# A change to a kernel

A Trainium2 kernel in raw Bass. Each change is traced through the code before it is run; then its result is given, and at the end why.

## The inputs

From the reference program:

~~~python
D_MODEL = 1024
BATCH = 1
SEQ = 256
DEPTH = 2
N_META = 16
CHUNK = 128
PAD = CHUNK - N_META
EPS = 1e-6
NEG_INF = -1e30
D_FF = 2816
FOX_HEADS = 8
FOX_DIM = 64
FOX_W = FOX_HEADS * FOX_DIM
GDN_HEADS = 4
GDN_DK = 128
GDN_DV = 128
GDN_CONV = 4
GDN_QKW = GDN_HEADS * GDN_DK
GDN_VW = GDN_HEADS * GDN_DV
GDN_QKV = 2 * GDN_QKW + GDN_VW
HYB_SIZES = (FOX_W, FOX_W, FOX_W, FOX_HEADS, GDN_QKV, GDN_HEADS, GDN_HEADS, GDN_VW)
HYB_IN = 3 * FOX_W + FOX_HEADS + GDN_QKV + 2 * GDN_HEADS + GDN_VW
MIX_W = FOX_W + GDN_VW
RWKV_HEAD = 64
RWKV_HEADS = D_MODEL // RWKV_HEAD
RWKV_DECAY_LORA = 64
RWKV_A_LORA = 64
RWKV_GATE_LORA = 160
RWKV_GN_EPS = 64e-5
_first_inputs = first_inputs
_narrow_inputs = first_inputs
ATTN_HEADS = 8
HEAD_DIM = 64
ATTN_W = ATTN_HEADS * 2 * HEAD_DIM
Q_BLOCK = 128
LRU_W = D_MODEL
LRU_BLOCKS = 8
LRU_BW = LRU_W // LRU_BLOCKS
LRU_C = 8.0
CONV_W = 4
N_BRANCH = 2
IN_COLS = 3 * ATTN_W + 2 * LRU_W + N_BRANCH * D_MODEL
PEER_HEADS = 8
N_KEYS = 128
def setup_inputs(seed=0):
    out = dict(first_inputs(seed))
    for name, value in second_inputs(seed + 1).items():
        if name != "x":
            out[name + "_2"] = value
    return out
def setup_inputs(seed=0):
    import zlib
    import numpy as np
    out = dict(_drawn_inputs(seed))
    spreads = {}
    factors = {'lambda_qk_2': 3.553,
     'subln_g_2': 29.877,
     'conv_b_2': 6.587,
     'gate_a_b_2': 23.674,
     'gate_x_b_2': 22.879}
    for name, (base, spread) in spreads.items():
        noise = np.random.default_rng([zlib.crc32(name.encode()), seed]).standard_normal(out[name].shape)
        drawn = base * np.exp(spread * noise) if base else spread * noise
        out[name] = __import__('jax').numpy.asarray(drawn.astype(out[name].dtype))
    for name, factor in factors.items():
        out[name] = (out[name] * factor).astype(out[name].dtype)
    return out
~~~

## The kernel

This version passes the check below. Parts that the changes do not touch are left out, as marked.

~~~python
import itertools
import math
from collections import namedtuple
from contextlib import ExitStack, contextmanager
import numpy as np
import concourse.bass as bass
from concourse import mybir
F32 = mybir.dt.float32
U32 = mybir.dt.uint32
ALU = mybir.AluOpType
ACT = mybir.ActivationFunctionType
AX = mybir.AxisListType.X
P = 128
D = 1024
KD = D // P
SEQ = 256
META = 16
T = SEQ + META
FF = 2816
KF = FF // P
EPS = 1e-6
FOX_H, FOX_D = 8, 64
GDN_H, GDN_D = 4, 128
CONV = 4
RWKV_H, RWKV_N = 16, 64
RWKV_PAIRS = RWKV_H // 2
GN_EPS = 64e-5
C = 64
# ... lines 29 to 34 stand in the diff
SLOT = REGION // 2
def named(**items):
    return namedtuple("Named", items)(**items)
def columns(spec):
    at, out = 0, {}
    for name, n in spec:
        out[name] = (at, n)
        at += n
    return out, at
VEC, NV = columns([
# ... lines 45 to 49 left out
CONST, NCONST = columns([
    ("ident", P), ("ones", P), ("spread_one", KD * P), ("pick_one", 2 * KD - 1),
    ("ones64", P), ("levels", LEVELS * C), ("strict", C), ("incl", C),
    ("causal", P), ("eye64", C), ("sign", 1), ("reset", TP), ("reset_all", TP), ("sel", FOX_H * P), ("sel_g64", GDN_H * C),
    ("spread_two", KD * P), ("pick_two", 4 * KD - 2),
])
NKEPT = CONST["ones64"][0]
def constant(cst, name, rows=slice(None), first=0, n=None):
    kept, early = cst
    at, wide = CONST[name]
    at, wide = at + first, wide if n is None else n
    return kept[rows, at:at + wide] if at < NKEPT else early[rows, at - NKEPT:at - NKEPT + wide]
def constants():
    c = np.zeros((P, NCONST), np.float32)
    def put(name, rows, value):
        at, n = CONST[name]
# ... lines 66 to 71 left out
    level = [(j >> (l + 1) == i >> (l + 1)) & ((i >> l) % 2 == 1) & ((j >> l) % 2 == 0) for l in range(LEVELS)]
# ... lines 73 to 86 left out
    for name, first, heads, wide, value in (("sel", ROW_F, FOX_H, P, -8.0), ("sel_g64", ROW_A, GDN_H, C, 1.0),
                                            ("sel", ROW_A, GDN_H, P, 1.0), ("sel", ROW_B, GDN_H, P, 1.0),
                                            ("spread_one", 0, KD, P, 1.0), ("spread_two", 0, 2 * KD, P // 2, 1.0)):
        at, n = CONST[name]
# ... lines 91 to 93 left out
class Steps:
    def __init__(self, eng, sem):
        self.eng, self.sem, self.n, self.calls = eng, sem, 0, 0
# ... lines 97 to 102 left out
    def loop(self, count, per):
        base, calls = self.n, self.calls
        with self.eng.Fori(0, count) as i:
            self.n = base + i * per
            yield i
        assert self.calls - calls == per, (self.calls - calls, per)
        self.n = base + count * per
@contextmanager
def phase(nc, *names, shared=(), gathers=False):
    with ExitStack() as ctx:
        sems = {n: ctx.enter_context(nc.semaphore(n)) for n in ("act_step", "dve_step", "pool_step") + names}
        with nc.Block() as block:
            yield block, named(**sems)
        if gathers:
            nc.gpsimd.dma_reset()
            nc.all_engine_barrier()
        for s in (*sems.values(), *shared):
            nc.sync.sem_clear(s)
        nc.all_engine_barrier()
class Weights:
# ... lines 123 to 125 left out
    def slot(self, region, s, wide):
        at = region * REGION + s * SLOT
        return self.ring[:, at:at + wide]
    def first(self, eng, region, tile, wide):
# ... lines 130 to 136 left out
def vec(ctx_vec, name, first=0, n=None):
    at, wide = VEC[name]
# ... lines 139 to 162 left out
        mm = pe.matmul(out[0:rows, :], pick, src[:, m, :], start=(m == 0), stop=(m == tiles - 1))
# ... lines 164 to 183 left out
def first_block(nc, a, w, x, xn, norm, late_const, cst, vcs, psum, psum_all):
    def const(name, rows=slice(None), first=0, n=None):
        return constant(cst, name, rows, first, n)
    ones, ident, ones64 = const("ones"), const("ident"), const("ones64")
# ... lines 188 to 206 left out
    def ffn(g, n, cols, gain, side_loads=()):
        wide = cols.stop - cols.start
        with nc.sbuf_tensor(f"hidden_{n}", [P, KF, wide], F32) as hid, nc.sbuf_tensor(f"gate_{n}", [P, 2, wide], F32) as gate:
# ... lines 210 to 268 left out
    def blocks(groups):
        return [(slice(q, q + C), slice(g * C, (g + 1) * C)) for g in range(groups) for q in (0, C)]
    def hold(pe, S, *waits):
        for sem, value in waits:
            pe.wait_ge(sem, value)
        pe.sem_inc(S.held, 1)
    STREAMS = 2
    def stream_columns(groups, s):
        n = groups * C // STREAMS
        return slice(s * n, (s + 1) * n)
    def solve_pe(pe, S, c, groups, b, banks_of):
        def products(s, out, left, right, done):
            first = stream_columns(groups, s).start
            for g in range(groups // STREAMS):
                for q in (slice(0, C), slice(C, P)):
                    mm = pe.matmul(out[q, g * C:(g + 1) * C], left(q, slice(first + g * C, first + (g + 1) * C)),
                                   right(q, slice(first + g * C, first + (g + 1) * C)), start=True, stop=True)
            mm.then_inc(done, 1)
        X, XT, Y = (lambda t: lambda q, sl: t[q, sl])(b.X), (lambda t: lambda q, sl: t[q, sl])(b.XT), (lambda t: lambda q, sl: t[q, sl])(b.Y)
        for s in range(STREAMS):
            hold(pe, S, (S.xt_ready, c * LEVELS * STREAMS + s + 1))
            products(s, banks_of[s][2], XT, lambda q, sl: ident[q, q], S.x_product)
        for l in range(1, LEVELS):
            for s in range(STREAMS):
                hold(pe, S, (S.x_ready, (c * (LEVELS - 1) + l - 1) * STREAMS + s + 1))
                products(s, banks_of[s][0], lambda q, sl: b.NL[q, l, sl], X, S.y_product)
            for s in range(STREAMS):
                hold(pe, S, (S.y_ready, (c * (LEVELS - 1) + l - 1) * STREAMS + s + 1), (S.xt_ready, (c * LEVELS + l - 1) * STREAMS + s + 1))
                products(s, banks_of[s][1], Y, XT, S.xt_product)
                if l < LEVELS - 1:
                    products(s, banks_of[s][2], XT, Y, S.x_product)
    def solve_act(act, S, c, groups, b, banks_of):
        for l in range(1, LEVELS):
            for s in range(STREAMS):
                act.wait_ge(S.y_product, (c * (LEVELS - 1) + l - 1) * STREAMS + s + 1)
                act.activation(b.Y[:, stream_columns(groups, s)], banks_of[s][0], ACT.Copy).then_inc(S.y_ready, 1)
    def solve_dve(dve, S, step, c, groups, b, banks_of, beside=None):
        masks = const("levels").rearrange("p (l i) -> p l i", l=LEVELS)
        n3 = b.NT.rearrange("p (g i) -> p g i", g=groups)
        def level(l):
            return dve.tensor_tensor(b.NL[:, l, :].rearrange("p (g i) -> p g i", g=groups), n3,
                                     masks[:, l, :].unsqueeze(1).to_broadcast([P, groups, C]), ALU.mult)
        step(level(0))
        eye = const("eye64").unsqueeze(1).to_broadcast([P, groups // STREAMS, C])
        for s in range(STREAMS):
            cols = stream_columns(groups, s)
            dve.tensor_tensor(b.XT[:, cols].rearrange("p (g i) -> p g i", i=C), b.NL[:, 0, cols].rearrange("p (g i) -> p g i", i=C),
                              eye, ALU.add).then_inc(S.xt_ready, 1)
        for l in range(1, LEVELS):
            last = level(l)
        if beside is not None:
            beside()
        for s in range(STREAMS):
            dve.wait_ge(S.x_product, c * (LEVELS - 1) * STREAMS + s + 1)
            dve.tensor_copy(b.X[:, stream_columns(groups, s)], banks_of[s][2]).then_inc(S.x_ready, 1)
        for l in range(1, LEVELS):
            for s in range(STREAMS):
                cols = stream_columns(groups, s)
                dve.wait_ge(S.xt_product, (c * (LEVELS - 1) + l - 1) * STREAMS + s + 1)
                if l < LEVELS - 1:
                    dve.wait_ge(S.x_product, (c * (LEVELS - 1) + l) * STREAMS + s + 1)
                    dve.wait_ge(S.x_ready, (c * (LEVELS - 1) + l - 1) * STREAMS + s + 1)
                    dve.tensor_tensor(b.X[:, cols], b.X[:, cols], banks_of[s][2], ALU.add).then_inc(S.x_ready, 1)
                dve.wait_ge(S.xt_ready, (c * LEVELS + l - 1) * STREAMS + s + 1)
                dve.tensor_tensor(b.XT[:, cols], b.XT[:, cols], banks_of[s][1], ALU.add).then_inc(S.xt_ready, 1)
        dve.wait_ge(S.xt_ready, (c + 1) * LEVELS * STREAMS)
    SOLVE = ("held", "xt_ready", "x_ready", "y_ready", "y_product", "xt_product", "x_product")
    def solver_buffers(cx, groups, name, Y, NL=None):
        n = groups * C
        sb = lambda k, shape: cx.enter_context(nc.sbuf_tensor(f"{name}_{k}", shape, F32))
        return named(NT=sb("NT", [P, n])[:, :], NL=sb("NL", [P, LEVELS, n]) if NL is None else NL[:, 0:LEVELS * n].rearrange("p (l n) -> p l n", l=LEVELS), X=sb("X", [P, n]), XT=sb("XT", [P, n]), Y=Y[:, 0:n])
    def hybrid(g):
# ... lines 341 to 343 left out
        with ExitStack() as cx:
# ... lines 345 to 439 left out
            with ExitStack() as c2:
# ... lines 441 to 523 left out
                with ExitStack() as c4:
                    sb4 = lambda n, shape: c4.enter_context(nc.sbuf_tensor(n, shape, F32))
                    BLOCKS = NC * GDN_H // 2
# ... lines 527 to 554 left out
                    with phase(nc, *SOLVE, "negated", "decay_scores", "scores", "decays", "d_exp", "turned", "turned_in", "attn_ready", "r_product", "r_ready",
# ... lines 556 to 569 left out
                                step(dve.tensor_tensor(blocks3(dmat[:, :]), blocks3(dmat[:, :]), const("incl").unsqueeze(1).to_broadcast([P, BLOCKS, C]), ALU.mult))
# ... lines 571 to 614 left out
                        def _(act):
# ... lines 616 to 621 left out
                            def take_out(c):
                                act.wait_ge(S.o_product, c + 1)
                                act.activation(ot[:, pair(c), :], psum[c % 2][:, 0:2 * P].rearrange("p (g n) -> p g n", g=2), ACT.Copy).then_inc(S.o_read, 1)
# ... lines 625 to 637 left out
                        def _(pe):
# ... lines 639 to 646 left out
                            def products(kind, right):
                                for c in range(NC):
                                    for h, g_, q in heads:
                                        mm = pe.matmul(score_block(kind, 2 * c + g_)[q, :], gk[:, h, tokens(c)], right[:, h, tokens(c)], start=True, stop=True)
                                mm.then_inc(S.scores, 1)
# ... lines 652 to 676 left out
                            for c in range(NC):
                                before = state[:, c % 2, :, :]
# ... lines 679 to 707 left out
            with ExitStack() as c6:
# ... lines 709 to 713 left out
                scores = lambda u: psum_all[:, (u % 2) * 1024:(u % 2 + 1) * 1024].rearrange("p (j k) -> p j k", j=2)
                turned = lambda j, m: psum[4][:, (2 * j + m) * P:(2 * j + m + 1) * P] if m < 2 else psum[5][:, j * P:(j + 1) * P]
                with phase(nc, "forgets", "forgets_in", "biased", "fox_scores", "added", "shifted", "exps", "probs", "turned", "turned_in", "fox_out", "fox_read") as (block, S):
# ... lines 717 to 758 left out
                    def _(dve):
                        step = Steps(dve, S.dve_step)
                        def take_out(u):
                            hp, n = units[u]
                            t0, tn = TOK_TILES[n]
                            dve.wait_ge(S.fox_out, u + 1)
                            dve.tensor_copy(mixed[:, hp, t0:t0 + tn], psum[6 + u % 2][:, 0:tn]).then_inc(S.fox_read, 1)
# ... lines 766 to 772 left out
                        for u, (hp, n) in enumerate(units):
# ... lines 774 to 780 left out
                            if u >= 2:
                                dve.wait_ge(S.turned, u - 1)
# ... lines 783 to 792 left out
                            dve.tensor_tensor(s, s, st[0:tn, 2, :].unsqueeze(2).to_broadcast(wide), ALU.mult).then_inc(S.probs, 1)
# ... lines 794 to 796 left out
                    def _(act):
# ... lines 798 to 804 left out
                        for h in range(FOX_H):
                            act.wait_ge(S.forgets, h + 1)
                            act.activation(plain[:, h, :], psum[4 + h % 4][:, 0:T], ACT.Copy).then_inc(S.forgets_in, 1)
                        for u, (hp, n) in enumerate(units):
                            t0, tn = TOK_TILES[n]
                            exps(u)
                            act.wait_ge(S.turned, u + 1)
# ... lines 812 to 814 left out
                            last = act.activation(pt[:, :, 0:min(n + 1, 2), 0:tn], both[:, :, 0:min(n + 1, 2), 0:tn], ACT.Copy) if n else \
                                act.activation(pt[0:tn, :, 0, 0:tn], both[0:tn, :, 0, 0:tn], ACT.Copy)
                            if n == 2:
                                km = TOK_TILES[2][1]
                                last = act.activation(pt[0:km, :, 2, 0:tn], psum[5][0:km, 0:2 * P].rearrange("p (j t) -> p j t", j=2)[:, :, 0:tn], ACT.Copy)
                            last.then_inc(S.turned_in, 1)
            with phase(nc, *NEXT_NORM, "tile_ready", "bank_free", shared=w.landed[(g + 1) % 2]) as (block, S):
# ... lines 822 to 826 left out
                    gemm_pe(pe, w, (g + 1) % 2, KD // 2, 2, mixed, banks[0:4], S.tile_ready, S.bank_free)
                @block.scalar
                def _(act):
                    squares_act(act, S, S.bank_free, 4, whole)
                @block.vector
# ... lines 832 to 838 stand in the diff
        k, v, gate = flat(kept.k), flat(kept.v), flat(kept.gate)
        rows = lambda t, n: t.rearrange("p (k m) -> p k m", m=n)
        return named(w1=rows(v[:, 0:512], 64), g2=v[:, 512:1536], g2b=v[0:32, 1536:2560], a1=rows(k[:, 0:512], 64),
                     w2a2=rows(k[0:64, 512:2560], D), g1=rows(gate[:, 0:KD * 160], 160))
    def rwkv(g, kept, lora):
        banks = [b[:, 0:T] for b in psum]
        MU_R, MU_W, MU_K, MU_V, MU_A, MU_G = range(6)
# ... lines 846 to 852 stand in the diff
                mix_a, mix_b = sb("mix_a", [P, KD, T], c0), sb("mix_b", [P, KD, T], c0)
                hw = bonus[0:64, 0:2, :]
                temp = norm.squares
                hg = temp[:, 0, :], temp[0:32, 1, :]
                ring = norm.sums[:, :], norm.rs[:, :]
                DECAY_OUT, RATE_OUT, GATE_IN, GATE_OUT, KK_SUM, RK_SUM, SIDE = 2, 10, 18, 20, 28, 36, 36
                side_bank = lambda n: banks[4 + n % 4]
                with phase(nc, *NORM, "mixed_w", "mixed_a", "mixed_k", "mixed_g", "mixed_v", "mixed_r", "side", "side_read", "k_ready", "k_free",
# ... lines 861 to 868 left out
                    def _(pe):
# ... lines 870 to 872 left out
                        def project(which, m, src, mixed, ready):
                            region = (g + which) % 2
                            if m % 2 == 0:
                                pe.wait_ge(w.landed[region][m // 2 % 2], 16 * (which // 2 * 2 + m // 4 + 1))
# ... lines 877 to 882 left out
                        def sum_bonus(m):
# ... lines 884 to 888 left out
                            pe.matmul(side_bank(RK_SUM + m), ones64, bonus[:, m, :], start=True, stop=True).then_inc(S.rk_sums, 1)
# ... lines 890 to 896 left out
                        for which, first in enumerate((DECAY_OUT, RATE_OUT)):
                            for m in range(KD):
                                if m == 0:
                                    pe.wait_ge(S.side_read, which + 1)
                                side_free(first + m)
                                pe.matmul(side_bank(first + m), lora.w2a2[:, which, m * P:(m + 1) * P], hw[:, which, :], start=True, stop=True).then_inc(S.side, 1)
# ... lines 903 to 1018 left out
                    def _(act):
# ... lines 1020 to 1024 left out
                        for first, to, bias in ((DECAY_OUT, cum, "w0"), (RATE_OUT, a_, "a0")):
                            for m in range(KD):
                                act.wait_ge(S.side, first + m + 1)
                                act.activation(to[:, m, 0:T], side_bank(first + m), ACT.Sigmoid, bias=vec(vcs, bias, m, 1)).then_inc(S.side_read, 1)
# ... lines 1029 to 1035 left out
                        act.activation(decay_mid[:, :, :], decay_mid[:, :, :], ACT.Exp, scale=-FALL)
                        act.activation(decay_end[:, :, :], decay_end[:, :, :], ACT.Exp, scale=-FALL)
# ... lines 1038 to 1041 left out
                        for m in range(KD):
                            act.wait_ge(S.side, GATE_OUT + m + 1)
                            act.activation(gate[:, m, :], side_bank(GATE_OUT + m), ACT.Copy).then_inc(S.side_read, 1)
                        def square_key(m):
# ... lines 1046 to 1048 left out
                            act.activation(temp[:, m % 2, :], kk[:, m, 0:T], ACT.Square).then_inc(S.kk_squares, 1)
                        square_key(0)
                        act.wait_ge(S.grown_read, KD)
                        for m in range(KD):
                            act.wait_ge(S.v_ready, m + 1)
                            act.activation(v[:, m, 0:T], banks[m % 4], ACT.Copy).then_inc(S.v_free, 1)
# ... lines 1055 to 1058 left out
                                act.wait_ge(S.kk_done, m - 1)
                            act.activation(ring[m % 2], side_bank(KK_SUM + m), ACT.Sqrt, bias=EPS).then_inc(S.kk_root, 1)
                            act.sem_inc(S.side_read, 1)
                        act.wait_ge(S.v_free, KD)
            with ExitStack() as c3:
# ... lines 1064 to 1179 stand in the diff
                with phase(nc, "sums", "centred", "y_squares", "variances", "y_root", "y_inverse", "y_spread") as (block, S):
                    @block.tensor
                    def _(pe):
                        for m in range(KD):
                            pe.matmul(tail_banks[m], ones64, yt[:, m, tail], start=True, stop=True).then_inc(S.sums, 1)
# ... lines 1185 to 1190 left out
                    def _(act):
                        act.wait_ge(S.centred, 1)
                        act.activation(sq[:, :, :], yt[:, :, tail], ACT.Square).then_inc(S.y_squares, 1)
# ... lines 1194 to 1196 left out
                    def _(dve):
                        step = Steps(dve, S.dve_step)
                        dve.wait_ge(S.sums, KD)
                        for m in range(KD):
                            last = dve.scalar_tensor_tensor(out=yt[:, m, tail], in0=tail_banks[m], scalar=-1.0 / RWKV_N, in1=yt[:, m, tail], op0=ALU.mult, op1=ALU.add)
# ... lines 1202 to 1204 left out
                        for m in range(KD):
                            dve.wait_ge(S.y_spread, m + 1)
                            last = dve.scalar_tensor_tensor(out=yt[:, m, tail], in0=yt[:, m, tail], scalar=vec(vcs, "ln_w", m, 1), in1=tail_banks[m],
# ... lines 1208 to 1214 left out
                with phase(nc, *NEXT_NORM, "tile_ready", "bank_free", shared=w.landed[(g + 3) % 2]) as (block, S):
# ... lines 1216 to 1225 left out
                    def _(dve):
                        dve.sem_inc(S.bank_free, 4)
# ... lines 1228 to 1231 left out
    with ExitStack() as late:
        kept = type(rwkv_keep)(*(late.enter_context(nc.sbuf_tensor(f"rw_{n}", shape, F32)) for n, shape in zip(rwkv_keep._fields, rwkv_keep)))
# ... lines 1234 to 1265 left out
BATCH = 4
# ... lines 1267 to 1272 left out
def constants2():
# ... lines 1274 to 1276 left out
    at, n = CONST2["alibi"]
    bias = np.where(rel[:, None, :] >= 0, -8.0 * slopes[None, :, None] * rel[:, None, :], 8 * NEG)
    c[:, at:at + n] = bias.reshape(P, n)
    at, n = CONST2["iota"]
    c[:, at:at + n] = np.arange(n)
    at, n = CONST2["alpha"]
    c[:, at:at + n] = ALPHA * np.eye(P)
    return c
def second_block(nc, a, w, h, spare, cst, psum, psum_all):
    with ExitStack() as ctx:
        vcs = ctx.enter_context(nc.sbuf_tensor("vec2_sb", [P, NV2], F32))
        cst2 = ctx.enter_context(nc.sbuf_tensor("const2_sb", [P, NCONST2], F32))
        small = ctx.enter_context(nc.sbuf_tensor("small2", [P, 8, KD], F32))
# ... lines 1290 to 1294 left out
        def const(name):
            return constant(cst, name)
        def vec2(name, first=0, n=None):
            at, wide = VEC2[name]
            return vcs[:, at + first:at + first + (wide if n is None else n)]
        ones, ident = const("ones"), const("ident")
# ... lines 1301 to 1335 left out
        with nc.Fori(0, DEPTH) as l:
            tile = {n: (lambda i, n=n: a[n][l, i]) for n in ("w_in2", "br_attn", "br_lru", "w_out2", "peer_q")}
            with ExitStack() as mixer:
# ... lines 1339 to 1347 left out
                with nc.sbuf_tensor("wv2", [P, KD, D], F32) as wv:
                    with phase(nc, "tile_ready", "bank_free", "vectors", "v_weights", "v_ready", "soft_exp", "soft_log", "lam_sums", "lam_exp",
# ... lines 1350 to 1382 left out
                        def _(dve):
# ... lines 1384 to 1391 left out
                            e, ln, u, one, q = (small[:, n, :] for n in range(5))
# ... lines 1393 to 1924 left out
    at = np.cumsum([0, 512, 512, 512, 8, 1536, 4, 4, 512])
# ... lines 1926 to 1987 left out
        xn = ctx.enter_context(nc.sbuf_tensor("xn", [P, KD, T], F32))
        kept = ctx.enter_context(nc.sbuf_tensor("cst", [P, NKEPT], F32))
        w = Weights(nc, ctx)
        psum_all = ctx.enter_context(nc.psum_tensor("psum_all", [P, 8 * 512], F32))
        psum = [psum_all[:, n * 512:(n + 1) * 512] for n in range(8)]
# ... lines 1993 to 2050 left out
~~~

## The check

Each version is built for the chip and then run in the instruction-level simulator with its race detector on. The run must end, and the outputs must be finite and agree with the reference within bounds. A version can fail by a data race, a semaphore race, a deadlock, NaN or inf, wrong values, a read of memory that it has not written, or a refusal by the build. The simulator fills memory that was never written with NaN and refuses most reads of bytes that still belong to an earlier tile.

## Change 1, to the kernel above

~~~diff
--- before.py
+++ after.py
@@ -29,6 +29,7 @@
 NC = -(-T // C)
 TP = NC * C
 LEVELS = 6
+LAST_LEVELS = (T - (NC - 1) * C - 1).bit_length()
 TOK_TILES = [(0, P), (P, P), (2 * P, T - 2 * P)]
 NEG = -1e30
 REGION = 5632
@@ -832,7 +833,7 @@
                 def _(dve):
                     dve.sem_inc(S.bank_free, 4)
                     add_back(dve, S, 1.0, banks[0:4], S.tile_ready, S.bank_free, whole, vec(vcs, "ffn_norm", KD, KD))
-    rwkv_keep = named(**{n: [P, KD, T] for n in ("gate", "bonus")}, **{n: [P, KD, TP] for n in ("r", "k", "v", "a", "kk")},
+    rwkv_keep = named(**{n: [P, KD, T] for n in ("gate", "bonus")}, **{n: [P, KD, TP] for n in ("k", "v", "a")}, kk_r=[P, 2, KD, TP],
                       decay_end=[P, KD, NC], decay_mid=[P, KD, NC])
     def lora_weights(kept):
         flat = lambda t: t[:, :, :].rearrange("p m t -> p (m t)")
@@ -846,7 +847,8 @@
         FALL = math.exp(-0.5)
         with ExitStack() as cx:
             sb = lambda n, shape, where=cx: where.enter_context(nc.sbuf_tensor(n, shape, F32))
-            gate, bonus, r, k, v, a_, kk, decay_end, decay_mid = kept
+            gate, bonus, k, v, a_, kk_r, decay_end, decay_mid = kept
+            kk, r = kk_r[:, 0, :, :], kk_r[:, 1, :, :]
             with ExitStack() as c0:
                 cum = sb("rw_cum", [P, KD, TP], c0)
                 xx = sb("xx", [P, KD, T], c0)
@@ -1064,116 +1066,254 @@
                 yt = v
                 with ExitStack() as c4:
                     G = RWKV_PAIRS
-                    arc = sb("arc", [P, G, 2 * C], c4)
-                    dup = {n: sb(f"{n}_dup", [P, G, 2, C], c4) for n in "bkv"}
-                    tok = {n: sb(f"{n}_tok", [P, G, C], c4) for n in "bkv"}
-                    rb, ak, rk = (sb(n, [P, G * C], c4) for n in ("arb_t", "aak_t", "ark_t"))
-                    rhs, U, state, scaled = (sb(n, [P, G, C], c4) for n in ("rw_rhs", "rw_u", "rw_state", "rw_scaled"))
-                    fac = sb("rw_fac", [P, 2, KD], c4)
-                    sv = solver_buffers(c4, G, "rw", xn[:, :, :].rearrange("p k t -> p (k t)"))
-                    solver_banks = [[psum[n][:, 0:G * C // STREAMS] for n in stream] for stream in ((0, 1, 2), (7, 6, 3))]
-                    pairs = [(g_, slice(q, q + C)) for g_ in range(G) for q in (0, C)]
-                    two = lambda n: psum_all[:, n * 512:(n + 2) * 512].rearrange("p (g i) -> p g i", g=G)
-                    one = lambda n: psum[n][:, :].rearrange("p (g i) -> p g i", g=G)
-                    with phase(nc, *SOLVE, "dve_held", "chunk_in", "scores", "scores_read", "turned", "turned_in", "rhs_product", "rhs_ready", "u_product",
-                               "u_ready", "y_out", "y_read", "s_product", "scaled_ready") as (block, S):
+                    n = G * C
+                    tok = {name: sb(f"{name}_tok", [P, 2, G, C], c4) for name in "bkv"}
+                    rb, ak, rk = (sb(name, [P, 2, n], c4) for name in ("arb_t", "aak_t", "ark_t"))
+                    rhs, U = (sb(name, [P, G, C], c4) for name in ("rw_rhs", "rw_u"))
+                    scaled = sb("rw_scaled", [P, 2, G, C], c4)
+                    carry = sb("rw_carry", [P, KD, NC], c4)
+                    NT, X = (sb(f"rw_{name}", [P, n], c4) for name in ("NT", "X"))
+                    NL = sb("rw_NL", [P, LEVELS - 1, n], c4)
+                    XT = sb("rw_XT", [P, 2, n], c4)
+                    Y = xn[:, :, :].rearrange("p k t -> p (k t)")[:, 0:n]
+                    tokens = lambda c: slice(c * C, (c + 1) * C)
+                    cols = [stream_columns(G, s) for s in range(STREAMS)]
+                    yx_bank, xt_bank = ([psum[i][:, 0:n // STREAMS] for i in two_banks] for two_banks in ((0, 2), (1, 3)))
+                    heads = [(g_, q) for g_ in range(G) for q in (slice(0, C), slice(C, P))]
+                    score_bank = psum_all[:, 4 * 512:6 * 512].rearrange("p (g n i) -> p g n i", g=G, n=2)
+                    bank6, bank7 = (psum[i][:, :].rearrange("p (g i) -> p g i", g=G) for i in (6, 7))
+                    turn_bank = {"b": bank6, "k": bank7, "v": bank6}
+                    depth = [LEVELS - 1] * (NC - 1) + [LAST_LEVELS - 1]
+                    x_count = lambda c, l, s: STREAMS * (sum(depth[:c]) + l) + s + 1
+                    y_count = lambda c, l, s: STREAMS * (sum(depth[:c]) + l - 1) + s + 1
+                    solved = lambda c: y_count(c, depth[c], STREAMS - 1)
+                    def wait_xt(eng, S, c, l, s):
+                        if l:
+                            eng.wait_ge(S.xt_ready, y_count(c, l, s))
+                        else:
+                            eng.wait_ge(S.xt_first, STREAMS * c + s + 1)
+                    with phase(nc, "carry_ready", "scores", "scores_read", "xt_first", "xt_ready", "x_ready", "y_ready", "x_product", "y_product", "xt_product", "levels_ready",
+                               "turned", "turned_in", "rhs_product", "rhs_ready", "u_product", "u_ready", "s_product", "scaled_ready", "y_out", "y_read") as (block, S):
                         @block.vector
                         def _(dve):
                             step = Steps(dve, S.dve_step)
-                            step(dve.memset(state[:, :, :], 0.0))
-                            b3 = lambda m: const(m).unsqueeze(1).to_broadcast([P, G, C])
-                            m3 = lambda t: t.rearrange("p (g i) -> p g i", i=C)
-                            def copy_doubled(at):
-                                for name, src in (("b", a_), ("k", k), ("v", v)):
-                                    for d in range(2):
-                                        dve.tensor_copy(dup[name][:, :, d, :], src[:, :, at])
-                            def copy_paired(at):
-                                dve.tensor_copy(arc[:, :, 0:C], kk[:, :, at])
-                                dve.tensor_copy(arc[:, :, C:2 * C], r[:, :, at]).then_inc(S.chunk_in, 1)
-                            def chunk(c, more):
-                                dve.tensor_copy(fac[:, 0, :], decay_mid[:, :, bass.ds(c, 1)].rearrange("p m o -> p (m o)"))
-                                step(dve.tensor_copy(fac[:, 1, :], decay_end[:, :, bass.ds(c, 1)].rearrange("p m o -> p (m o)")))
-                                dve.tensor_tensor(scaled[:, :, :], state[:, :, :], fac[:, 0, :].unsqueeze(2).to_broadcast([P, G, C]),
-                                                  ALU.mult).then_inc(S.scaled_ready, 1)
+                            blocks = lambda t: t.rearrange("p (g i) -> p g i", i=C)
+                            mask = lambda name, first=0: const(name, first=first, n=C).unsqueeze(1).to_broadcast([P, G, C])
+                            def take_b(c):
                                 dve.wait_ge(S.scores, 2 * c + 1)
-                                dve.tensor_tensor(m3(sv.NT), two(0)[:, :, 0:C], b3("strict"), ALU.mult)
-                                dve.tensor_tensor(m3(rb[:, :]), two(0)[:, :, C:2 * C], b3("incl"), ALU.mult)
+                                if c >= 2:
+                                    dve.wait_ge(S.y_out, c - 1)
+                                step(dve.tensor_tensor(blocks(NT[:, :]), score_bank[:, :, 0, :], mask("strict"), ALU.mult))
+                                dve.tensor_tensor(blocks(rb[:, c % 2, :]), score_bank[:, :, 1, :], mask("incl"), ALU.mult).then_inc(S.scores_read, 1)
+                                if c >= 2:
+                                    dve.wait_ge(S.u_product, c - 1)
+                                step(dve.tensor_tensor(blocks(XT[:, c % 2, :]), blocks(NT[:, :]), mask("levels"), ALU.mult))
+                                for s in range(STREAMS):
+                                    part = blocks(XT[:, c % 2, cols[s]])
+                                    dve.tensor_tensor(part, part, const("eye64").unsqueeze(1).to_broadcast([P, G // STREAMS, C]), ALU.add).then_inc(S.xt_first, 1)
+                            def take_k(c):
                                 dve.wait_ge(S.scores, 2 * c + 2)
-                                dve.tensor_tensor(m3(ak[:, :]), two(2)[:, :, 0:C], b3("strict"), ALU.mult)
-                                dve.tensor_tensor(m3(rk[:, :]), two(2)[:, :, C:2 * C], b3("incl"), ALU.mult).then_inc(S.scores_read, 1)
-                                dve.wait_ge(S.scores_read, c + 1)
-                                solve_dve(dve, S, step, c, G, sv, solver_banks)
+                                dve.tensor_tensor(blocks(ak[:, c % 2, :]), score_bank[:, :, 0, :], mask("strict"), ALU.mult)
+                                dve.tensor_tensor(blocks(rk[:, c % 2, :]), score_bank[:, :, 1, :], mask("incl"), ALU.mult).then_inc(S.scores_read, 1)
+                            def level_masks(c, ls):
+                                for l in ls:
+                                    if l <= depth[c]:
+                                        if c:
+                                            dve.wait_ge(S.y_product, y_count(c - 1, l, STREAMS - 1))
+                                        dve.tensor_tensor(blocks(NL[:, l - 1, :]), blocks(NT[:, :]), mask("levels", l * C), ALU.mult).then_inc(S.levels_ready, 1)
+                            def first_x(c):
+                                for s in range(STREAMS):
+                                    dve.wait_ge(S.x_product, x_count(c, 0, s))
+                                    dve.tensor_copy(X[:, cols[s]], yx_bank[s]).then_inc(S.x_ready, 1)
+                            def level(c, l):
+                                if l > depth[c]:
+                                    return
+                                for s in range(STREAMS):
+                                    if l < depth[c]:
+                                        dve.wait_ge(S.x_product, x_count(c, l, s))
+                                        dve.wait_ge(S.x_ready, x_count(c, l - 1, s))
+                                        dve.tensor_tensor(X[:, cols[s]], X[:, cols[s]], yx_bank[s], ALU.add).then_inc(S.x_ready, 1)
+                                    dve.wait_ge(S.xt_product, y_count(c, l, s))
+                                    wait_xt(dve, S, c, l - 1, s)
+                                    dve.tensor_tensor(XT[:, c % 2, cols[s]], XT[:, c % 2, cols[s]], xt_bank[s], ALU.add).then_inc(S.xt_ready, 1)
+                            def take_rhs(c):
                                 dve.wait_ge(S.rhs_product, c + 1)
-                                dve.tensor_copy(rhs[:, :, :], one(3)).then_inc(S.rhs_ready, 1)
+                                dve.tensor_copy(rhs[:, :, :], bank6).then_inc(S.rhs_ready, 1)
+                            def carry_state(c):
                                 dve.wait_ge(S.s_product, c + 1)
-                                step(dve.tensor_tensor(state[:, :, :], scaled[:, :, :], one(6), ALU.add))
-                                step(dve.tensor_tensor(state[:, :, :], state[:, :, :], fac[:, 1, :].unsqueeze(2).to_broadcast([P, G, C]), ALU.mult))
-                                dve.sem_inc(S.dve_held, 1)
-                                if more:
-                                    copy_doubled(bass.ts(c + 1, C))
-                                dve.wait_ge(S.y_out, c + 1)
-                                dve.sem_inc(S.dve_held, 1)
-                                if more:
-                                    copy_paired(bass.ts(c + 1, C))
-                                step(dve.tensor_copy(yt[:, :, bass.ts(c, C)], one(5)))
-                                dve.sem_inc(S.y_read, 1)
-                            dve.sem_inc(S.y_read, 1)
-                            copy_doubled(slice(0, C))
-                            copy_paired(slice(0, C))
-                            with step.loop(NC - 1, 5) as c:
-                                chunk(c, True)
-                            chunk(NC - 1, False)
+                                new = scaled[:, (c + 1) % 2, :, :]
+                                fall = carry[:, :, c + 1:c + 2].to_broadcast([P, G, C])
+                                if c:
+                                    step(dve.tensor_tensor(new, scaled[:, c % 2, :, :], bank6, ALU.add))
+                                    dve.tensor_tensor(new, new, fall, ALU.mult).then_inc(S.scaled_ready, 1)
+                                else:
+                                    dve.tensor_tensor(new, bank6, fall, ALU.mult).then_inc(S.scaled_ready, 1)
+                                dve.wait_ge(S.scaled_ready, c + 1)
+                            step(dve.tensor_tensor(carry[:, :, 1:NC], decay_end[:, :, 0:NC - 1], decay_mid[:, :, 1:NC], ALU.mult))
+                            take_b(0)
+                            take_k(0)
+                            level_masks(0, range(1, 4))
+                            for c in range(NC):
+                                first_x(c)
+                                level_masks(c, range(4, LEVELS))
+                                if c:
+                                    take_rhs(c - 1)
+                                level(c, 1)
+                                level(c, 2)
+                                if c:
+                                    carry_state(c - 1)
+                                level(c, 3)
+                                if c + 1 < NC:
+                                    take_b(c + 1)
+                                    level(c, 4)
+                                    take_k(c + 1)
+                                    level_masks(c + 1, range(1, 4))
+                                    level(c, 5)
+                            take_rhs(NC - 1)
+                            dve.wait_ge(S.rhs_ready, NC)
                         @block.scalar
                         def _(act):
-                            with act.Fori(0, NC) as c:
-                                for n, name in enumerate("bkv"):
-                                    act.wait_ge(S.turned, 3 * c + n + 1)
-                                    src = two(4 + 2 * (n % 2))
-                                    act.activation(tok[name][0:C, :, :], src[0:C, :, 0:C], ACT.Copy)
-                                    act.activation(tok[name][C:P, :, :], src[C:P, :, C:2 * C], ACT.Copy).then_inc(S.turned_in, 1)
-                                solve_act(act, S, c, G, sv, solver_banks)
+                            def take_y(c, l):
+                                for s in range(STREAMS):
+                                    act.wait_ge(S.y_product, y_count(c, l, s))
+                                    act.activation(Y[:, cols[s]], yx_bank[s], ACT.Copy).then_inc(S.y_ready, 1)
+                            def take_turned(c, name):
+                                act.wait_ge(S.turned, 3 * c + "bkv".index(name) + 1)
+                                act.activation(tok[name][:, c % 2, :, :], turn_bank[name], ACT.Copy).then_inc(S.turned_in, 1)
+                            def take_u(c):
                                 act.wait_ge(S.u_product, c + 1)
-                                act.activation(U[:, :, :], one(4), ACT.Copy).then_inc(S.u_ready, 1)
+                                act.activation(U[:, :, :], bank7, ACT.Copy).then_inc(S.u_ready, 1)
+                            def take_out(c):
+                                n = min(C, T - c * C)
+                                act.wait_ge(S.y_out, c + 1)
+                                act.activation(yt[:, :, c * C:c * C + n], bank7[:, :, 0:n], ACT.Copy).then_inc(S.y_read, 1)
+                            for name in "bkv":
+                                take_turned(0, name)
+                            for c in range(NC):
+                                take_y(c, 1)
+                                if c:
+                                    take_u(c - 1)
+                                take_y(c, 2)
+                                take_y(c, 3)
+                                if c:
+                                    take_out(c - 1)
+                                if c + 1 < NC:
+                                    take_y(c, 4)
+                                    take_turned(c + 1, "b")
+                                    take_y(c, 5)
+                                    take_turned(c + 1, "k")
+                                    take_turned(c + 1, "v")
+                            take_u(NC - 1)
+                            take_out(NC - 1)
+                            act.wait_ge(S.y_read, NC)
                         @block.tensor
                         def _(pe):
-                            with pe.Fori(0, NC) as c:
-                                hold(pe, S, (S.chunk_in, c + 1))
-                                for n, name in ((0, "b"), (2, "k")):
-                                    for g_, q in pairs:
-                                        mm = pe.matmul(two(n)[q, g_, :], dup[name][q, g_, 0, :], arc[q, g_, :], start=True, stop=True)
-                                    mm.then_inc(S.scores, 1)
-                                pe.wait_ge(S.y_read, c + 1)
-                                for n, name in enumerate("bkv"):
-                                    if n == 2:
-                                        pe.wait_ge(S.turned_in, 3 * c + 1)
-                                    for g_ in range(G):
-                                        mm = pe.transpose(two(4 + 2 * (n % 2))[:, g_, :], dup[name][:, g_, :, :].rearrange("p d i -> p (d i)"), ident)
-                                    mm.then_inc(S.turned, 1)
-                                hold(pe, S, (S.scores_read, c + 1))
-                                pe.wait_ge(S.turned_in, 3 * c + 2)
-                                solve_pe(pe, S, c, G, sv, solver_banks)
-                                hold(pe, S, (S.turned_in, 3 * c + 3), (S.scaled_ready, c + 1))
-                                for g_, q in pairs:
-                                    sl = slice(g_ * C, (g_ + 1) * C)
-                                    pe.matmul(one(3)[q, g_, :], arc[q, g_, 0:C], scaled[q, g_, :], start=True, stop=False)
-                                    mm = pe.matmul(one(3)[q, g_, :], ak[q, sl], tok["v"][q, g_, :], start=False, stop=True)
+                            def products(s, out, left, right, done):
+                                for g_ in range(G // STREAMS):
+                                    for q in (slice(0, C), slice(C, P)):
+                                        at = slice(cols[s].start + g_ * C, cols[s].start + (g_ + 1) * C)
+                                        mm = pe.matmul(out[q, g_ * C:(g_ + 1) * C], left(q, at), right(q, at), start=True, stop=True)
+                                mm.then_inc(done, 1)
+                            def scores(c, which, src):
+                                if c or which:
+                                    pe.wait_ge(S.scores_read, 2 * c + which)
+                                for g_, q in heads:
+                                    mm = pe.matmul(score_bank[q, g_, :, :], src[q, g_, tokens(c)], kk_r[q, :, g_, tokens(c)], start=True, stop=True)
+                                mm.then_inc(S.scores, 1)
+                            def turn(c, name):
+                                if name == "v":
+                                    pe.wait_ge(S.turned_in, 3 * c + 1)
+                                elif c >= 2:
+                                    pe.wait_ge(*{"b": (S.scaled_ready, c - 1), "k": (S.y_read, c - 1)}[name])
+                                elif c == 1:
+                                    pe.wait_ge(S.turned_in, 3)
+                                for g_, q in heads:
+                                    mm = pe.matmul(turn_bank[name][q, g_, :], {"b": a_, "k": k, "v": v}[name][q, g_, tokens(c)], ident[q, q], start=True, stop=True)
+                                mm.then_inc(S.turned, 1)
+                            def first_x(c):
+                                for s in range(STREAMS):
+                                    wait_xt(pe, S, c, 0, s)
+                                    if c:
+                                        pe.wait_ge(S.y_ready, y_count(c - 1, depth[c - 1], s))
+                                    products(s, yx_bank[s], lambda q, at: XT[q, c % 2, at], lambda q, at: ident[q, q], S.x_product)
+                            def level(c, l):
+                                if l > depth[c]:
+                                    return
+                                pe.wait_ge(S.levels_ready, sum(depth[:c]) + l)
+                                for s in range(STREAMS):
+                                    pe.wait_ge(S.x_ready, x_count(c, l - 1, s))
+                                    products(s, yx_bank[s], lambda q, at: NL[q, l - 1, at], lambda q, at: X[q, at], S.y_product)
+                                for s in range(STREAMS):
+                                    pe.wait_ge(S.y_ready, y_count(c, l, s))
+                                    wait_xt(pe, S, c, l - 1, s)
+                                    products(s, xt_bank[s], lambda q, at: Y[q, at], lambda q, at: XT[q, c % 2, at], S.xt_product)
+                                    if l < depth[c]:
+                                        products(s, yx_bank[s], lambda q, at: XT[q, c % 2, at], lambda q, at: Y[q, at], S.x_product)
+                            def block_of(t, c, g_, q):
+                                return t[q, c % 2, g_ * C:(g_ + 1) * C]
+                            def right_side(c):
+                                pe.wait_ge(S.turned_in, 3 * min(c + 2, NC))
+                                pe.wait_ge(S.scores_read, 2 * c + 2)
+                                if c:
+                                    pe.wait_ge(S.scaled_ready, c)
+                                for g_, q in heads:
+                                    if c:
+                                        pe.matmul(bank6[q, g_, :], kk[q, g_, tokens(c)], scaled[q, c % 2, g_, :], start=True, stop=False)
+                                    mm = pe.matmul(bank6[q, g_, :], block_of(ak, c, g_, q), tok["v"][q, c % 2, g_, :], start=not c, stop=True)
                                 mm.then_inc(S.rhs_product, 1)
-                                hold(pe, S, (S.rhs_ready, c + 1), (S.xt_ready, (c + 1) * LEVELS * STREAMS))
-                                for g_, q in pairs:
-                                    mm = pe.matmul(one(4)[q, g_, :], sv.XT[q, g_ * C:(g_ + 1) * C], rhs[q, g_, :], start=True, stop=True)
+                            def unknowns(c):
+                                pe.wait_ge(S.rhs_ready, c + 1)
+                                pe.wait_ge(S.xt_ready, solved(c))
+                                if c:
+                                    pe.wait_ge(S.y_read, c)
+                                for g_, q in heads:
+                                    mm = pe.matmul(bank7[q, g_, :], block_of(XT, c, g_, q), rhs[q, g_, :], start=True, stop=True)
                                 mm.then_inc(S.u_product, 1)
-                                hold(pe, S, (S.u_ready, c + 1))
-                                for g_, q in pairs:
-                                    sl = slice(g_ * C, (g_ + 1) * C)
-                                    pe.matmul(one(6)[q, g_, :], tok["b"][q, g_, :], U[q, g_, :], start=True, stop=False)
-                                    mm = pe.matmul(one(6)[q, g_, :], tok["k"][q, g_, :], tok["v"][q, g_, :], start=False, stop=True)
+                            def new_state(c):
+                                pe.wait_ge(S.u_ready, c + 1)
+                                for g_, q in heads:
+                                    pe.matmul(bank6[q, g_, :], tok["b"][q, c % 2, g_, :], U[q, g_, :], start=True, stop=False)
+                                    mm = pe.matmul(bank6[q, g_, :], tok["k"][q, c % 2, g_, :], tok["v"][q, c % 2, g_, :], start=False, stop=True)
                                 mm.then_inc(S.s_product, 1)
-                                for g_, q in pairs:
-                                    sl = slice(g_ * C, (g_ + 1) * C)
-                                    pe.matmul(one(5)[q, g_, :], scaled[q, g_, :], arc[q, g_, C:2 * C], start=True, stop=False)
-                                    pe.matmul(one(5)[q, g_, :], U[q, g_, :], rb[q, sl], start=False, stop=False)
-                                    mm = pe.matmul(one(5)[q, g_, :], tok["v"][q, g_, :], rk[q, sl], start=False, stop=True)
+                            def out(c):
+                                n = min(C, T - c * C)
+                                pe.wait_ge(S.u_ready, c + 1)
+                                for g_, q in heads:
+                                    o = bank7[q, g_, 0:n]
+                                    if c:
+                                        pe.matmul(o, scaled[q, c % 2, g_, :], r[q, g_, c * C:c * C + n], start=True, stop=False)
+                                    pe.matmul(o, U[q, g_, :], block_of(rb, c, g_, q)[:, 0:n], start=not c, stop=False)
+                                    mm = pe.matmul(o, tok["v"][q, c % 2, g_, :], block_of(rk, c, g_, q)[:, 0:n], start=False, stop=True)
                                 mm.then_inc(S.y_out, 1)
+                            scores(0, 0, a_)
+                            turn(0, "b")
+                            turn(0, "k")
+                            scores(0, 1, k)
+                            turn(0, "v")
+                            for c in range(NC):
+                                first_x(c)
+                                if c:
+                                    right_side(c - 1)
+                                level(c, 1)
+                                if c:
+                                    unknowns(c - 1)
+                                level(c, 2)
+                                if c:
+                                    new_state(c - 1)
+                                level(c, 3)
+                                if c:
+                                    out(c - 1)
+                                if c + 1 < NC:
+                                    scores(c + 1, 0, a_)
+                                    level(c, 4)
+                                    scores(c + 1, 1, k)
+                                    turn(c + 1, "b")
+                                    level(c, 5)
+                                    turn(c + 1, "k")
+                                    turn(c + 1, "v")
+                            right_side(NC - 1)
+                            unknowns(NC - 1)
+                            out(NC - 1)
                 tail_banks = [b[:, 0:T - META] for b in psum]
                 sq = sb("rw_sq", [P, KD, T - META], c3)
                 inverse = sb("rw_inverse", [RWKV_H, T - META], c3)[:, :]
~~~

### Trace

1. Hunks in order.
 - Constants: `LAST_LEVELS` is added. T = 272, C = 64, NC = 5, TP = 320, so it is `(272-256-1).bit_length()` = 4.
 - `rwkv_keep`: `r` and `kk` merge into `kk_r=[P, 2, KD, TP]`. The unpacking makes `kk` and `r` views of halves 0 and 1.
 - Buffers: `arc`, `dup`, `state`, `fac` and the shared solver buffers go. `tok`, `rb`, `ak`, `rk`, `XT` and `scaled` get two slots; `NL` has five levels; `carry` is new.
 - Banks: yx 0 and 2, xt 1 and 3, scores 4 and 5, banks 6 and 7 for the rest.
 - Vector, scalar and tensor programs: the register loops become Python loops, chunk c's solve interleaved with the tail of c-1 and the scores of c+1, on new semaphores.

2. Fields. Order is gate, bonus, k, v, a, kk_r, decay_end, decay_mid, matching the unpacking. `lora_weights` uses only k, v and gate. Half 0 is kk and half 1 is r, the old `arc` order. The padding columns of kk, r, k, v and a were read by the old chunk copies too; their writers are left out but wrote those names, now views. Lines between that use `kk[:, m, 0:T]` index a view legally.

3. Space, in floats per partition. Old: arc 1024, dup 3072, tok 1536, rb/ak/rk 1536, four state-like buffers 2048, fac 16, solver 4608; total 13840. New: tok 3072, rb/ak/rk 3072, rhs and U 1024, scaled 1024, carry 40, NT and X 1024, NL 2560, XT 1024; total 12840. The kept buffers are unchanged in size. Space shrinks.

4. Counts. `depth` = [5,5,5,5,3]. x products per chunk: level 0 to depth-1, that is depth per stream. y and xt products: levels 1 to depth. `x_count(0,0,0)` = 1; `x_count(1,0,0)` = 11 after ten increments in chunk 0; `y_count(4,3,1)` = 2*(20+2)+2 = 46 and total xt increments are 2*23 = 46. `levels_ready` rises once per level in order 1..3 then 4..5, and the tensor engine waits for `sum(depth[:c]) + l`. All agree.

5. Does the shared yx bank get overwritten early? Level l: y product after `x_ready` (c,l-1,s), scalar read, `y_ready`; the x product follows the wait on `y_ready`; the vector read gives `x_ready` (c,l). At the last level no x product is made, and `first_x(c+1)` waits `y_ready` of `depth[c]`. Closed.

6. Does the xt bank at level 1 of chunk c race with the vector read of chunk c-1, level 5? `xt_first` for c is raised by `take_b(c)`, before `level(c-1,5)`, so that wait alone does not cover it. But `level(c,1)` first waits `x_ready` (c,0,s), raised by `first_x(c)`, which the vector queue runs after all of `level(c-1,5)`. VectorE is strict FIFO by the Trainium skill's TensorE page, and that increment belongs to a later instruction of the same queue. Closed by `pe.wait_ge(S.x_ready, x_count(c, l - 1, s))`.

7. Is XT updated while the x product still reads it as stationary? At l < depth the vector engine waits `x_product` (c,l,s) before adding to X, then adds to XT. At l = depth no such product exists. XT slot reuse: `take_b(c)` waits `u_product` c-1, which is `unknowns(c-2)`. X is overwritten by `first_x(c+1)` only after `x_product` (c+1,0), later than every y product of c. Y is rewritten only after a y product that follows its readers; matmuls complete in program order by that same page.

8. NT and NL. `take_b(c+1)` overwrites NT after `level_masks(c, 4..5)` in the same queue, and between them `level(c,2)` waits `x_ready` (c,1,s), raised by `level(c,1)`, which is issued after those masks; `step` separates the write from later reads. `NL[l-1]` is rewritten after `y_product` (c-1,l,1). Mask l sits at `first=l*C`, as in the old solver.

9. Scores. `score_bank` is 8*2*64 = 1024 columns, head pairs 0-3 in bank 4, 4-7 in bank 5, so each [64,128] output stays in one bank. `scores(c,0)` waits `scores_read` 2c, `scores(c,1)` waits 2c+1; `take_b` and `take_k` raise one each. `rb` reuse waits `y_out` c-1, covering `rk` too; `ak` was last read by `right_side(c-2)`, earlier than `u_product` c-1.

10. Bank 6. Middle trip c = 2: `right_side(1)` waits `turned_in` 9, so chunk 2's b and v have been read. `new_state(1)` follows `u_ready` 2, which depends on `rhs_ready` 2. `turn(3,"b")` waits `scaled_ready` 2, raised by `carry_state(1)`. `turn(3,"v")` waits `turned_in` 10. At c = 1, `turn(1,"b")` waits `turned_in` 3. Closed.

11. Bank 7. `unknowns(1)` waits `y_read` 1 and follows `right_side(1)`, so the k turn is read. `out(1)` waits `u_ready` 2. `turn(3,"k")` waits `y_read` 2, raised by `take_out(1)`. Last trip: `right_side(4)` waits `turned_in` min(6,5)*3 = 15; `unknowns(4)` waits `y_read` 4.

12. Slots of tok, U, rhs and scaled. `take_turned(c)` follows `turn(c)`, issued after `out(c-2)`. `take_u(c)` follows `unknowns(c)`, after `out(c-1)`. `take_rhs(c)` follows `right_side(c)`, after `unknowns(c-1)`. `carry_state(c)` writes slot (c+1)%2, last read by `out(c-1)`; its wait on `s_product` c+1 is on a later matmul. Closed.

13. Is there a cyclic wait? Trip 2: vector runs first_x, masks 4-5, rhs(1), levels 1, 2, carry(1), level 3, take_b(3), level 4, take_k(3), masks, level 5. Tensor runs first_x, right_side(1), level 1, unknowns(1), level 2, new_state(1), level 3, out(1), scores b, level 4, scores k, turn b, level 5, turns k and v. Scalar runs y1, u(1), y2, y3, out(1), y4, turned b, y5, turned k, v. `take_b(3)` needs `scores` 7, `y_out` 2 and `u_product` 2, all issued before level 4. `scores(3,1)` needs `scores_read` 7 from `take_b(3)`. `unknowns(1)` needs `rhs_ready` 2, issued before vector level 1. Each wait points to earlier work. Trip 0 skips the tails: `turn(0,"v")` needs only `turned_in` 1. Trip 4 stops at level 3, then the tails run.

14. Arithmetic. Old: scaled = state*mid(c), state = (scaled+S)*end(c). New: scaled(c+1) = (scaled(c)+S)*end(c)*mid(c+1), which is `carry` at c+1; index 0 is never read. Chunk 0 has zero state, so its terms are skipped and `start=not c` opens the groups. Each group opens and closes before the next in its bank and quadrants, so clearing the written-bits does no harm. A matmul against `ident[q, q]` yields the same token-major block as the old transpose half.

15. Last chunk: 16 valid tokens need mask levels 0 to 3, and depth 3 gives them. Rows past 16 are finite, are masked by `incl` and `strict`, and only columns 0:16 are written to `yt`; the tail ends at T = 272. No state follows. `take_out(c)` overwrites v's chunk c long after `turn(c,"v")` read it.

16. Operands and dropped `hold`s. PSUM operands belong to TensorE, VectorE and ScalarE only; vector instructions have at most one PSUM input; moving width is at most 128. `held` served no waiter in the printed lines, and passing tensor code such as `project` puts a plain wait before matmuls. The semaphore list has 24 entries, fewer than before; `carry_ready` is merely unused.

17. Weighing: no fault found. The riskiest access is the first xt-bank write of each chunk, closed by the `x_ready` wait of step 6. What remains is left-out code that might still use `kept.r` or `kept.kk`. The forecast is a pass.

Verdict before the run: it passes the check (chance of passing: 88 in 100).

### Result

The version passed the check. It also gave the right result on a Trainium2 chip.

## Why change 1 passed

A near version failed with a data race:

~~~text
RaceCondition: Single-core race (core 0)
READ(rw_XT) without proper synchronization with prior op WRITE(rw_XT) which is DVE instruction #837, but this READ is only synchronized with DVE instructions through #836.
Prior Instruction I-4964 : DVE TensorTensor wait:S[xt_ready]>=8 out=[dt.float32@rw_XT_set+256:[[1024, 128], [1, 256]]] in=[dt.float32@rw_XT_set+256:[[1024, 128], [1, 256]], dt.float32@psum_all_set+1536:[[4096, 128], [1, 256]]] op=AluOpType.add  update:S[xt_ready]++1
[cut]
~~~

From that version to this one (the hunks that bear on the fault; one other is left out):

~~~diff
--- before.py
+++ after.py
@@ -1085,10 +1085,13 @@
                     turn_bank = {"b": bank6, "k": bank7, "v": bank6}
                     depth = [LEVELS - 1] * (NC - 1) + [LAST_LEVELS - 1]
-                    before = lambda c, extra: STREAMS * sum(d + extra for d in depth[:c])
-                    x_count = lambda c, l, s: before(c, 0) + STREAMS * l + s + 1
-                    y_count = lambda c, l, s: before(c, 0) + STREAMS * (l - 1) + s + 1
-                    xt_count = lambda c, l, s: before(c, 1) + STREAMS * l + s + 1
-                    solved = lambda c: xt_count(c, depth[c], STREAMS - 1)
-                    with phase(nc, "carry_ready", "scores", "scores_read", "xt_ready", "x_ready", "y_ready", "x_product", "y_product", "xt_product", "levels_ready",
+                    x_count = lambda c, l, s: STREAMS * (sum(depth[:c]) + l) + s + 1
+                    y_count = lambda c, l, s: STREAMS * (sum(depth[:c]) + l - 1) + s + 1
+                    solved = lambda c: y_count(c, depth[c], STREAMS - 1)
+                    def wait_xt(eng, S, c, l, s):
+                        if l:
+                            eng.wait_ge(S.xt_ready, y_count(c, l, s))
+                        else:
+                            eng.wait_ge(S.xt_first, STREAMS * c + s + 1)
+                    with phase(nc, "carry_ready", "scores", "scores_read", "xt_first", "xt_ready", "x_ready", "y_ready", "x_product", "y_product", "xt_product", "levels_ready",
                                "turned", "turned_in", "rhs_product", "rhs_ready", "u_product", "u_ready", "s_product", "scaled_ready", "y_out", "y_read") as (block, S):
                         @block.vector
@@ -1108,5 +1111,5 @@
                                 for s in range(STREAMS):
                                     part = blocks(XT[:, c % 2, cols[s]])
-                                    dve.tensor_tensor(part, part, const("eye64").unsqueeze(1).to_broadcast([P, G // STREAMS, C]), ALU.add).then_inc(S.xt_ready, 1)
+                                    dve.tensor_tensor(part, part, const("eye64").unsqueeze(1).to_broadcast([P, G // STREAMS, C]), ALU.add).then_inc(S.xt_first, 1)
                             def take_k(c):
                                 dve.wait_ge(S.scores, 2 * c + 2)
@@ -1132,5 +1135,5 @@
                                         dve.tensor_tensor(X[:, cols[s]], X[:, cols[s]], yx_bank[s], ALU.add).then_inc(S.x_ready, 1)
                                     dve.wait_ge(S.xt_product, y_count(c, l, s))
-                                    dve.wait_ge(S.xt_ready, xt_count(c, l - 1, s))
+                                    wait_xt(dve, S, c, l - 1, s)
                                     dve.tensor_tensor(XT[:, c % 2, cols[s]], XT[:, c % 2, cols[s]], xt_bank[s], ALU.add).then_inc(S.xt_ready, 1)
                             def take_rhs(c):
@@ -1230,5 +1233,5 @@
                             def first_x(c):
                                 for s in range(STREAMS):
-                                    pe.wait_ge(S.xt_ready, xt_count(c, 0, s))
+                                    wait_xt(pe, S, c, 0, s)
                                     if c:
                                         pe.wait_ge(S.y_ready, y_count(c - 1, depth[c - 1], s))
@@ -1243,5 +1246,5 @@
                                 for s in range(STREAMS):
                                     pe.wait_ge(S.y_ready, y_count(c, l, s))
-                                    pe.wait_ge(S.xt_ready, xt_count(c, l - 1, s))
+                                    wait_xt(pe, S, c, l - 1, s)
                                     products(s, xt_bank[s], lambda q, at: Y[q, at], lambda q, at: XT[q, c % 2, at], S.xt_product)
                                     if l < depth[c]:
~~~

The easiest place to break is the count that guards `XT`. VectorE runs `take_b(c + 1)` between `level(c, 3)` and `level(c, 4)`, so the next chunk's two start increments come before the current chunk's last four.

The near version put both kinds on `xt_ready`. After level 3 of chunk 0 the value is 8. `take_b(1)` makes it 10, and 10 is `xt_count(0, 4, 1)`, the value TensorE awaits before the level 5 product. The level 4 write need not have happened.

The message fits. The prior write waits `xt_ready>=8`, which is `xt_count(0, 3, 1)`. It writes offset 256 and reads PSUM column 1536, bank 3, so it is stream 1 at level 4. The reader is not named, but is likely the level 5 `xt_product` matmul. Its `x_ready` wait covers the X add just before, which is likely #836, and not #837.

Here `take_b` raises `xt_first`, and `wait_xt` asks `xt_ready` for `y_count(0, 4, 1)` = 8. Only level adds raise it, so 8 means that the level 4 adds of both streams are done. The deciding rule comes from the code: a count names a write only if increments occur in the counted order. The message confirms it.

The trace in hindsight. The forecast was right. Step 4 touches the deciding point: it recounts `xt_ready` as level adds only, 46 in all, but compares the total and not the order. It never says why the start increments need `xt_first`; step 6 notes that `take_b(c)` runs before `level(c-1,5)`, but uses this only for the PSUM bank. Step 17 ranks that bank as riskiest, and the near run shows a read of `XT` instead.

Step 16 is false: "24 entries, fewer than before". With the three step semaphores both versions have 24: 21 named now, and 7 in `SOLVE` plus 14 before.

Step 2 rested on left-out lines for the padding, and step 16 on printed waiters only for `held`. The result settles step 17's doubt about left-out uses of `kept.r` or `kept.kk`.

To carry over. When chunks are interleaved in software, list each semaphore's increments in the engine's new program order and check that every awaited number still falls on the intended write. Early increments for the next chunk need their own semaphore or a count that includes them, unless another wait covers the write.
